# Finer interleaving of the next unit's projection and its evacuation with the mLSTM and RG-LRU units, with the RG-LRU Vector steps reordered

A Trainium2 kernel in raw Bass, reviewed for correctness before it was run.

## The reference

~~~python
import jax, jax.numpy as jnp
from jax import lax
import numpy as np
D_MODEL = 1024
BATCH = 1
SEQ = 1024
DEPTH = 1
PLE_DIM = 256
EPS = 1e-6
RG_WIDTH = 512
RG_BLOCKS = 8
RG_BLOCK_DIM = RG_WIDTH // RG_BLOCKS
RG_CONV = 4
RG_C = 8.0
FOX_HEADS = 8
FOX_HEAD_DIM = 64
FOX_WIDTH = FOX_HEADS * FOX_HEAD_DIM
FOX_QBLOCK = 128
FOX_F_BIAS = 3.0
ML_HEADS = 4
ML_HEAD_DIM = 128
ML_WIDTH = ML_HEADS * ML_HEAD_DIM
ML_CHUNK = 128
ML_F_BIAS = 3.0
MIX_WIDTH = RG_WIDTH + FOX_WIDTH + ML_WIDTH
IN_SIZES = (RG_WIDTH, RG_WIDTH,
            FOX_WIDTH, FOX_WIDTH, FOX_WIDTH, FOX_HEADS, FOX_WIDTH,
            ML_WIDTH, ML_WIDTH, ML_WIDTH, ML_HEADS, ML_HEADS, ML_WIDTH, ML_WIDTH)
IN_WIDTH = sum(IN_SIZES)
kernel_name = "hybrid_rglru_fox_mlstm_parallel_heads"
def rmsnorm(x, g):
    x32 = x.astype(jnp.float32)
    y = x32 * lax.rsqrt(jnp.mean(x32 * x32, axis=-1, keepdims=True) + EPS)
    return (y * g.astype(jnp.float32)).astype(x.dtype)
def rglru(xr, conv_w, conv_b, wa, ba, wx, bx, lam):
    B, S, _ = xr.shape
    xc = lax.conv_general_dilated(xr, conv_w[:, None, :], window_strides=(1,), padding=[(RG_CONV - 1, 0)],
                                  dimension_numbers=("NWC", "WIO", "NWC"), feature_group_count=RG_WIDTH) + conv_b
    xb = xc.reshape(B, S, RG_BLOCKS, RG_BLOCK_DIM)
    r = jax.nn.sigmoid(jnp.einsum('bsnc,ncd->bsnd', xb, wa).reshape(B, S, RG_WIDTH) + ba)
    i = jax.nn.sigmoid(jnp.einsum('bsnc,ncd->bsnd', xb, wx).reshape(B, S, RG_WIDTH) + bx)
    log_a = -RG_C * r.astype(jnp.float32) * jax.nn.softplus(-lam.astype(jnp.float32))
    a = jnp.exp(log_a)
    b = jnp.sqrt(-jnp.expm1(2.0 * log_a)) * (i * xc).astype(jnp.float32)
    def combine(left, right):
        a1, b1 = left
        a2, b2 = right
        return a1 * a2, a2 * b1 + b2
    _, h = lax.associative_scan(combine, (a, b), axis=1)
    return h.astype(xr.dtype)
def forgetting_attention(q, k, v, f_logit, b_f, q_g, k_g):
    B, S, _ = q.shape
    def heads(t):
        return t.reshape(B, S, FOX_HEADS, FOX_HEAD_DIM)
    qh = rmsnorm(heads(q), q_g).astype(jnp.float32).transpose(0, 2, 1, 3)
    kh = rmsnorm(heads(k), k_g).astype(jnp.float32).transpose(0, 2, 1, 3)
    vh = heads(v).astype(jnp.float32).transpose(0, 2, 1, 3)
    log_f = jax.nn.log_sigmoid(f_logit.astype(jnp.float32) + b_f.astype(jnp.float32))
    c = jnp.cumsum(log_f, axis=1).transpose(0, 2, 1)
    scale = FOX_HEAD_DIM ** -0.5
    kpos = jnp.arange(S)
    def block(j):
        start = j * FOX_QBLOCK
        qb = lax.dynamic_slice_in_dim(qh, start, FOX_QBLOCK, axis=2)
        cq = lax.dynamic_slice_in_dim(c, start, FOX_QBLOCK, axis=2)
        s = jnp.einsum('bhqd,bhkd->bhqk', qb, kh) * scale + cq[..., :, None] - c[..., None, :]
        qpos = start + jnp.arange(FOX_QBLOCK)
        mask = kpos[None, :] <= qpos[:, None]
        s = jnp.where(mask, s, -jnp.inf)
        w = jax.nn.softmax(s, axis=-1)
        return jnp.einsum('bhqk,bhkd->bhqd', w, vh)
    outs = lax.map(block, jnp.arange(S // FOX_QBLOCK))
    return outs.transpose(1, 0, 3, 2, 4).reshape(B, S, FOX_WIDTH).astype(q.dtype)
def mlstm(q, k, v, i_logit, f_logit, o_logit, b_i, b_f):
    B, S, _ = q.shape
    NC = S // ML_CHUNK
    def heads(t):
        return t.reshape(B, NC, ML_CHUNK, ML_HEADS, ML_HEAD_DIM).transpose(1, 0, 3, 2, 4).astype(jnp.float32)
    def gates(g, bias):
        g = g.astype(jnp.float32) + bias.astype(jnp.float32)
        return g.reshape(B, NC, ML_CHUNK, ML_HEADS).transpose(1, 0, 3, 2)
    qc = heads(q)
    kc = heads(k) * (ML_HEAD_DIM ** -0.5)
    vc = heads(v)
    ig = gates(i_logit, b_i)
    lf = jax.nn.log_sigmoid(gates(f_logit, b_f))
    causal = jnp.tril(jnp.ones((ML_CHUNK, ML_CHUNK), dtype=bool))
    def step(carry, inp):
        C, n, m = carry
        qt, kt, vt, it, ft = inp
        bcum = jnp.cumsum(ft, axis=-1)
        D = jnp.where(causal, bcum[..., :, None] - bcum[..., None, :] + it[..., None, :], -jnp.inf)
        inter = bcum + m[..., None]
        m_t = jnp.maximum(inter, jnp.max(D, axis=-1))
        sc = jnp.einsum('bhtd,bhsd->bhts', qt, kt) * jnp.exp(D - m_t[..., None])
        w_inter = jnp.exp(inter - m_t)
        num = w_inter[..., None] * jnp.einsum('bhtd,bhde->bhte', qt, C) + jnp.einsum('bhts,bhse->bhte', sc, vt)
        den = w_inter * jnp.einsum('bhtd,bhd->bht', qt, n) + jnp.sum(sc, axis=-1)
        h = num / jnp.maximum(jnp.abs(den), jnp.exp(-m_t))[..., None]
        b_last = bcum[..., -1]
        g = b_last[..., None] - bcum + it
        m_new = jnp.maximum(b_last + m, jnp.max(g, axis=-1))
        wk = jnp.exp(g - m_new[..., None])
        decay = jnp.exp(b_last + m - m_new)
        C_new = decay[..., None, None] * C + jnp.einsum('bhs,bhsd,bhse->bhde', wk, kt, vt)
        n_new = decay[..., None] * n + jnp.einsum('bhs,bhsd->bhd', wk, kt)
        return (C_new, n_new, m_new), h
    init = (jnp.zeros((B, ML_HEADS, ML_HEAD_DIM, ML_HEAD_DIM), jnp.float32),
            jnp.zeros((B, ML_HEADS, ML_HEAD_DIM), jnp.float32),
            jnp.zeros((B, ML_HEADS), jnp.float32))
    _, hs = lax.scan(step, init, (qc, kc, vc, ig, lf))
    h = hs.transpose(1, 0, 3, 2, 4).reshape(B, S, ML_WIDTH)
    return (jax.nn.sigmoid(o_logit.astype(jnp.float32)) * h).astype(q.dtype)
def setup_inputs(seed: int = 0) -> dict:
    key = jax.random.key(seed)
    ks = jax.random.split(key, 20)
    def nrm(k, shape, scale):
        return scale * jax.random.normal(k, shape, jnp.float32)
    u = jax.random.uniform(ks[10], (DEPTH, RG_WIDTH), jnp.float32, minval=0.9, maxval=0.999)
    a0 = u ** (1.0 / RG_C)
    rg_lambda = jnp.log(a0) - jnp.log1p(-a0)
    return {
        "x": nrm(ks[0], (BATCH, SEQ, D_MODEL), 1.0),
        "p": nrm(ks[1], (DEPTH, BATCH, SEQ, PLE_DIM), 1.0),
        "norm_g": 1.0 + nrm(ks[2], (DEPTH, D_MODEL), 0.02),
        "w_in": nrm(ks[3], (DEPTH, D_MODEL, IN_WIDTH), D_MODEL ** -0.5),
        "rg_conv_w": nrm(ks[4], (DEPTH, RG_CONV, RG_WIDTH), RG_CONV ** -0.5),
        "rg_conv_b": nrm(ks[5], (DEPTH, RG_WIDTH), 0.01),
        "rg_wa": nrm(ks[6], (DEPTH, RG_BLOCKS, RG_BLOCK_DIM, RG_BLOCK_DIM), RG_BLOCK_DIM ** -0.5),
        "rg_ba": nrm(ks[7], (DEPTH, RG_WIDTH), 0.01),
        "rg_wx": nrm(ks[8], (DEPTH, RG_BLOCKS, RG_BLOCK_DIM, RG_BLOCK_DIM), RG_BLOCK_DIM ** -0.5),
        "rg_bx": nrm(ks[9], (DEPTH, RG_WIDTH), 0.01),
        "rg_lambda": rg_lambda,
        "fox_b_f": FOX_F_BIAS + nrm(ks[11], (DEPTH, FOX_HEADS), 0.5),
        "fox_q_g": 1.0 + nrm(ks[12], (DEPTH, FOX_HEAD_DIM), 0.02),
        "fox_k_g": 1.0 + nrm(ks[13], (DEPTH, FOX_HEAD_DIM), 0.02),
        "ml_b_i": nrm(ks[14], (DEPTH, ML_HEADS), 0.5),
        "ml_b_f": ML_F_BIAS + nrm(ks[15], (DEPTH, ML_HEADS), 0.5),
        "w_out": nrm(ks[16], (DEPTH, MIX_WIDTH, D_MODEL), (MIX_WIDTH ** -0.5) * ((2 * DEPTH) ** -0.5)),
        "ple_norm_g": 1.0 + nrm(ks[17], (DEPTH, D_MODEL), 0.02),
        "w_ple_gate": nrm(ks[18], (DEPTH, D_MODEL, D_MODEL), D_MODEL ** -0.5),
        "w_ple": nrm(ks[19], (DEPTH, PLE_DIM, D_MODEL), 0.5 * PLE_DIM ** -0.5),
    }
def reference(x, p, norm_g, w_in, rg_conv_w, rg_conv_b, rg_wa, rg_ba, rg_wx, rg_bx, rg_lambda,
              fox_b_f, fox_q_g, fox_k_g, ml_b_i, ml_b_f, w_out, ple_norm_g, w_ple_gate, w_ple):
    splits = np.cumsum(IN_SIZES)[:-1].tolist()
    h = x
    for l in range(DEPTH):
        u = rmsnorm(h, norm_g[l])
        z = jnp.einsum('bsd,de->bse', u, w_in[l])
        (rg_x, rg_gate, fq, fk, fv, ff, f_gate,
         mq, mk, mv, mi, mf, mo, m_gate) = jnp.split(z, splits, axis=-1)
        y_rg = rglru(rg_x, rg_conv_w[l], rg_conv_b[l], rg_wa[l], rg_ba[l], rg_wx[l], rg_bx[l],
                     rg_lambda[l]) * jax.nn.silu(rg_gate)
        y_fox = forgetting_attention(fq, fk, fv, ff, fox_b_f[l], fox_q_g[l], fox_k_g[l]) * jax.nn.silu(f_gate)
        y_ml = mlstm(mq, mk, mv, mi, mf, mo, ml_b_i[l], ml_b_f[l]) * jax.nn.silu(m_gate)
        y = jnp.concatenate([y_rg, y_fox, y_ml], axis=-1)
        h = h + jnp.einsum('bse,ed->bsd', y, w_out[l])
        gate = jax.nn.sigmoid(jnp.einsum('bsd,de->bse', rmsnorm(h, ple_norm_g[l]), w_ple_gate[l]))
        h = h + gate * jnp.einsum('bsp,pd->bsd', p[l], w_ple[l])
    return h
_drawn_inputs = setup_inputs
def setup_inputs(seed=0):
    import zlib
    import numpy as np
    out = dict(_drawn_inputs(seed))
    spreads = {}
    factors = {'rg_conv_b': 4.632,
     'rg_ba': 64.0,
     'rg_bx': 64.0,
     'fox_b_f': 25.064,
     'fox_q_g': 8.0,
     'fox_k_g': 8.0,
     'ml_b_f': 21.477,
     'ple_norm_g': 64.0}
    for name, (base, spread) in spreads.items():
        noise = np.random.default_rng([zlib.crc32(name.encode()), seed]).standard_normal(out[name].shape)
        drawn = base * np.exp(spread * noise) if base else spread * noise
        out[name] = __import__('jax').numpy.asarray(drawn.astype(out[name].dtype))
    for name, factor in factors.items():
        out[name] = (out[name] * factor).astype(out[name].dtype)
    return out
~~~

## The kernel before

This version passed the check below.

Parts that the change does not touch are left out, as marked.

~~~python
from contextlib import ExitStack
import concourse.bass as bass
from concourse import mybir
ALU = mybir.AluOpType
ACT = mybir.ActivationFunctionType
AX_X = mybir.AxisListType.X
F32 = mybir.dt.float32
FR = mybir.dt.float32r
P = 128
S = 1024
D = 1024
KD = D // P
HALF = 512
SB = S // P
PLE = 256
KP = PLE // P
EPS = 1e-6
KB = 1024
RG_W, FOX_W, ML_W = 512, 512, 512
FOX_H, FOX_D = 8, 64
ML_H = 4
CH = 128
NC = S // CH
CV = 130
RG_C = 8.0
NEG = -3.0e38
C_RX, C_RG = 0, 512
C_FQ, C_FK, C_FV, C_FF, C_FG = 1024, 1536, 2048, 2560, 2568
C_MQ, C_MK, C_MV, C_MI, C_MF, C_MO, C_MG = 3080, 3592, 4104, 4616, 4620, 4624, 5136
UNIT = {
# ... lines 31 to 35 left out
TURNS = 4
FIRST = {None: 0, "F": 1, "M": 1 + 4 * 4, "R": 1 + 4 * 4 + 4 * 5}
BEFORE = {"F": 0, "M": 4, "R": 8}
FOX_ROW = RG_W // P
def spread(total, slots):
    return [total * (n + 1) // slots for n in range(slots)]
FOX_LEAD = 32
PARAMS = 14
FA, FD = 13, 8
MA, MD = 16, 21
RA, RD = 9, 11
# ... lines 47 to 56 left out
def hybrid(nc, x, p, norm_g, w_in, conv_w, conv_b, wa, ba, wx, bx, lam, fox_b_f, q_g, k_g, ml_b_i, ml_b_f,
           w_out, ple_g, w_gate, w_ple, out):
    ctx = ExitStack()
    with ctx:
        BASE = 16512
        top = nc.sbuf_usable_end
        arena = ctx.enter_context(nc.sbuf_tensor("arena", [P, (top - BASE - 96) // 4], F32))
# ... lines 64 to 69 left out
        def sem(name):
            return ctx.enter_context(nc.semaphore(name))
# ... lines 72 to 77 left out
        Y = 100 * KB
        yt = at("yt", [P, 12, S], F32, Y)
        Y1, Y2, Y0 = Y, Y + 16 * KB, Y + 32 * KB
        C = Y + 48 * KB
# ... lines 82 to 90 left out
        SC = C + 4096
# ... lines 92 to 119 left out
        SM = S1 + 32 * KB
# ... lines 121 to 137 left out
        ti2 = [at(f"ti{i}", [P, CV], F32, Y0 + 12 * KB + 544 * (5 + i)) for i in range(2)]
        xc, tr, ti, tt, l1, l2, tg = [at(n, [P, S], F32, S1 + 4 * KB * i) for i, n in
                                      enumerate(("xc", "tr", "ti", "tt", "l1", "l2", "tg"))]
        wad = at("wad", [P, 2, P], F32, S1 + 28 * KB)
        rcol = at("rcol", [P, 8], F32, S1 + 35 * KB + 256)
        wo = at("wo", [P, 12, 2, D], FR, 0)
        raw = zst[2:4]
        ysh = [at("ysh0", [P, HALF], FR, 96 * KB), at("ysh1", [P, HALF], FR, SC)]
        ysl = [at("ysl0", [P, HALF], FR, 98 * KB), at("ysl1", [P, HALF], FR, SC + 2 * KB)]
# ... lines 147 to 157 left out
        ps = [ctx.enter_context(nc.psum_tensor(f"ps{i}", [P, 2 * HALF], F32)) for i in range(4)]
# ... lines 159 to 161 left out
        c_dram = nc.dram_tensor("c_scratch", [FOX_H, 2, S], F32).ap()
        g_dram = nc.dram_tensor("g_scratch", [ML_H, S], F32).ap()
        wl_dram = nc.dram_tensor("wl_scratch", [ML_H, NC], F32).ap()
# ... lines 165 to 196 left out
        s_mht = sem("ml_hT")
        s_ra, s_rd, s_rg, s_rw = sem("rg_act"), sem("rg_dve"), sem("rg_gates"), sem("rg_weights_loaded")
        s_rz = sem("rg_weights_cleared")
        s_oh, s_ow = sem("wo_hi"), sem("wo_split")
# ... lines 201 to 251 left out
        def _(g):
# ... lines 253 to 284 left out
            def split(kind, turn):
                for b, (B, slot, _) in enumerate(blocks(kind, turn)):
                    g.wait_ge(s_wd[slot], 16 * uses(kind, turn, b))
                    if not (isinstance(B, int) and B < 3):
                        g.wait_ge(s_z, 2 * (B - 1))
                    g.tensor_tensor(tick[:, 2:3], tick[:, 0:1], tick[:, 1:2], ALU.add)
                    g.tensor_copy(wh[slot][:, :, :], wraw[slot][:, :, :]).then_inc(s_wh, 1)
                    g.wait_ge(s_wh, B)
# ... lines 293 to 299 left out
        def _(pe):
            mm = nc.tensor.matmul
            def z_steps(kind, turn):
                for b, (B, slot, _) in enumerate(blocks(kind, turn)):
                    for half in range(2):
# ... lines 305 to 307 left out
                        for k in range(KD):
# ... lines 309 to 314 left out
                            yield
            def run(steps, n):
                for _ in range(n):
                    if next(steps, 0) == 0:
                        break
            pe.wait_ge(s_id, 2)
# ... lines 321 to 340 left out
            first = z_steps("F", 0)
            run(first, 32)
            pe.wait_ge(s_ga, 10)
            for half in range(2):
# ... lines 345 to 348 left out
                last.then_inc(s_gt, 1)
            run(first, 64)
            def fox(a, kind, turn):
                steps = z_steps(kind, turn)
                total = 16 * len(UNIT[kind])
                run(steps, 6)
                pe.wait_ge(s_unit, a + 1)
                pe.wait_ge(s_gc, 2)
                pe.wait_ge(s_ze, 2 * (FIRST["F"] + 4 * a + 2) + 2)
                for half in range(2):
                    bank = (p_t, p_o)[half]
                    for i in range(4):
                        last = nc.tensor.transpose(bank[:, i * P:(i + 1) * P],
                                                   zst[2][:, (4 * half + i) * P:][:, 0:P], ident[:, :])
                    last.then_inc(s_vt, 1)
                pe.wait_ge(s_hm, 3)
                for n in range(2):
# ... lines 366 to 369 left out
                    last.then_inc(s_ms, 1)
                    run(steps, 3)
                run(steps, min(FOX_LEAD, total) - 12)
                def scores(t):
                    h, i = t // SB, t % SB
# ... lines 375 to 383 left out
                    for c0 in range(0, n, HALF):
                        c1 = min(c0 + HALF, n)
                        o = bank[:, c0:c1]
                        diag = c1 == n
# ... lines 388 to 391 left out
                    last.then_inc(s_sc, 1)
                upto = spread(total - min(FOX_LEAD, total), 16)
                scores(0)
                scores(1)
                for t in range(16):
# ... lines 397 to 399 left out
                    for g in range(groups):
                        n_g = 24 * a + 12 * h + max(0, i - 4) * 2 + min(i, 4) + g
                        if t == 0 and g == 0:
                            pe.wait_ge(s_vl, 2 * a + 2)
                        else:
                            pe.wait_ge(s_pl, n_g)
                        for j in range(4 * g, min(4 * g + 4, i + 1)):
                            last = nc.tensor.transpose(p_t[:, (j % 4) * P:(j % 4 + 1) * P],
                                                       pr[t % 2][:, j * P:(j + 1) * P], ident[:, :])
                        last.then_inc(s_pt, 1)
                        if g == 0 and t + 2 < 16:
                            scores(t + 2)
                    run(steps, upto[t] - (upto[t - 1] if t else 0))
                    n_g += 1
                    pe.wait_ge(s_ph, n_g)
                    pe.wait_ge(s_pl, n_g)
                    if t:
                        pe.wait_ge(s_oa, 16 * a + t)
                    for j in range(i + 1):
                        last = mm(p_o[:, 0:2 * P], vhl[:, j, h, :], pt[:, j, :], start=(j == 0), stop=(j == i))
                    last.then_inc(s_pv, 1)
                run(steps, 100)
            def mlstm(m, kind, turn):
                steps = z_steps(kind, turn)
                total = 16 * len(UNIT[kind])
                done = min(24, total // 2)
                upto = spread(total - done, NC)
                pe.wait_ge(s_unit, 4 + m + 1)
                pe.wait_ge(s_md, MD * m + 1)
                for half in range(2):
                    for i in range(4 * half, 4 * half + 4):
                        last = nc.tensor.transpose(p_s[1][:, i * P:(i + 1) * P], zst[1][:, i * P:(i + 1) * P],
                                                   ident[:, :])
                last.then_inc(s_mkt, 1)
                run(steps, done // 3)
                for half in range(2):
                    bank = (p_t, p_o)[half]
                    for i in range(4):
                        last = nc.tensor.transpose(bank[:, i * P:(i + 1) * P],
                                                   zst[2][:, (4 * half + i) * P:][:, 0:P], ident[:, :])
                    last.then_inc(s_mvt, 1)
                run(steps, done // 3)
                pe.wait_ge(s_ma, MA * m + 2)
                pe.wait_ge(s_md, MD * m + 7)
                for c in range(NC):
                    o = p_s[0][:, c * CH:(c + 1) * CH]
                    cs = slice(c * CH, (c + 1) * CH)
                    mm(o, kth[:, cs], qth[:, cs], start=True, stop=False)
                    mm(o, kth[:, cs], qtl[:, cs], start=False, stop=False)
                    last = mm(o, ktl[:, cs], qth[:, cs], start=False, stop=True)
                    if c % 4 == 3:
                        last.then_inc(s_mst, 1)
                run(steps, done - 2 * (done // 3))
                for c in range(NC):
                    cs = slice(c * CH, (c + 1) * CH)
                    todo = upto[c] - (upto[c - 1] if c else 0)
                    if c == 0:
                        pe.wait_ge(s_md, MD * m + 11)
                        pe.wait_ge(s_ma, MA * m + 13)
# ... lines 459 to 473 left out
                    mm(o, scl[:, cs], vh2[:, c, :], start=False, stop=True).then_inc(s_mx2, 1)
                    run(steps, todo // 2)
                    if c:
                        pe.wait_ge(s_mcl, (NC - 1) * m + c)
# ... lines 478 to 482 left out
                    mm(o, qtl[:, cs], chi[c % 2][:, :], start=False, stop=True).then_inc(s_mi, 1)
                    run(steps, todo - todo // 2)
                pe.wait_ge(s_md, MD * m + 21)
                for i in range(NC):
                    last = nc.tensor.transpose(p_s[0][:, i * P:(i + 1) * P], hn[:, i, 0:P], ident[:, :])
                last.then_inc(s_mht, 1)
                run(steps, 100)
            def rglru(r, kind, turn):
                steps = z_steps(kind, turn)
                run(steps, 8)
                pe.wait_ge(s_unit, 8 + r + 1)
                pe.wait_ge(s_rw, 64 * (r + 1))
                pe.wait_ge(s_rd, RD * r + 4)
                for gate in range(2):
                    for half in range(2):
                        cs = slice(half * HALF, (half + 1) * HALF)
                        last = mm(p_s[gate][:, cs], wad[:, gate, :], xc[:, cs], start=True, stop=True)
                    last.then_inc(s_rg, 1)
                run(steps, 100)
            with pe.Fori(0, TURNS - 1) as a:
                fox(a, "F", a + 1)
# ... lines 504 to 575 left out
        def _(act):
# ... lines 577 to 636 left out
            def save(kind, turn, upto, state, frees=None):
                while state[0] < upto // 8:
                    n = state[0]
                    b, half = n // 2, n % 2
                    B = FIRST[kind] + len(UNIT[kind]) * turn + b
                    act.wait_ge(s_z, 2 * B + half + 1)
                    if half == 0 and frees:
                        act.wait_ge(*frees[b])
                    af(zst[b][:, half * HALF:(half + 1) * HALF], pz[half], ACT.Copy).then_inc(s_ze, 1)
                    state[0] += 1
            st = [0]
            save("F", 0, 32, st)
            act.wait_ge(s_gm, 1)
            act.wait_ge(s_gd, 3)
# ... lines 651 to 671 left out
            act.dma_start(c_dram[:, 1, :], crow[32:40, :].bitcast(F32)).then_inc(s_gw, 16)
            save("F", 0, 64, st)
            def fox(a, kind, turn):
                state = [0]
                total = 16 * len(UNIT[kind])
                frees = [(s_fd, FD * a + 1), (s_fd, FD * a + 2), (s_vt, 2 * a + 2), (s_og, a + 1), (s_ga, 1)]
                act.wait_ge(s_unit, a + 1)
                act.wait_ge(s_gc, 2)
# ... lines 680 to 684 left out
                for n in range(2):
                    act.wait_ge(s_ze, 2 * (FIRST["F"] + 4 * a + n) + 2)
                    af(pr[n][:, :], zst[n][:, :], ACT.Square).then_inc(s_fa, 1)
                act.wait_ge(s_ze, 2 * (FIRST["F"] + 4 * a + 3) + 2)
                af(og[:, :], zst[3][:, :], ACT.Tanh, scale=0.5).then_inc(s_fa, 1)
                for half in range(2):
                    act.wait_ge(s_vt, 2 * a + half + 1)
# ... lines 692 to 700 left out
                act.wait_ge(s_fd, FD * a + 1)
                save(kind, turn, min(8, total), state, frees)
                af(qs[0][0:64, :], rq[0][0:64, :], ACT.Copy).then_inc(s_fa, 1)
                af(qs[1][64:128, :], rq[0][64:128, :], ACT.Copy).then_inc(s_fa, 1)
                act.wait_ge(s_fd, FD * a + 2)
                af(ka[0][0:64, :], rq[1][0:64, :], ACT.Copy).then_inc(s_fa, 1)
                save(kind, turn, min(16, total), state, frees)
                af(ka[1][64:128, :], rq[1][64:128, :], ACT.Copy).then_inc(s_fa, 1)
                af(ka[0][64:128, :], rq[1][0:64, :], ACT.Copy).then_inc(s_fa, 1)
                af(ka[1][0:64, :], rq[1][64:128, :], ACT.Copy).then_inc(s_fa, 1)
                save(kind, turn, min(FOX_LEAD, total), state, frees)
                done = min(FOX_LEAD, total)
                upto = spread(total - done, 16)
                def probs(t):
                    h, i = t // SB, t % SB
# ... lines 716 to 722 left out
                for t in range(16):
                    h, i = t // SB, t % SB
                    for g in range(i // 4 + 1):
                        n_g = 24 * a + ngroups(t) + g
                        act.wait_ge(s_pt, n_g + 1)
                        if g == 0 and t:
                            act.wait_ge(s_pv, 16 * a + t)
                        j0, j1 = 4 * g, min(4 * g + 4, i + 1)
                        af(pt[:, j0:j1, 0:P], p_t[:, 0:(j1 - j0) * P].rearrange("p (j q) -> p j q", q=P), ACT.Copy)\
                            .then_inc(s_ph, 1)
# ... lines 733 to 736 left out
                        act.wait_ge(s_ot, 16 * a + t)
                    hi, lo = (slice(0, 64), slice(64, 128)) if h == 0 else (slice(64, 128), slice(0, 64))
                    af(oc[hi, :], p_o[lo, 0:2 * P], ACT.Copy).then_inc(s_oc, 1)
                    save(kind, turn, done + upto[t], state, frees)
            def mlstm(m, kind, turn):
                state = [0]
                total = 16 * len(UNIT[kind])
                done = min(24, total // 2)
                upto = spread(total - done, NC)
                frees = [(s_md, MD * m + 6), (s_md, MD * m + 11), (s_mvt, 2 * m + 2), (s_md, MD * m + 17),
                         (s_md, MD * m + 17)]
                B0 = FIRST["M"] + 5 * m
                act.wait_ge(s_unit, 4 + m + 1)
                act.dma_start(eg[:, :, :].rearrange("p c t -> p (c t)"),
                              g_dram[bass.ds(m, 1), :].broadcast_to([P, S])).then_inc(s_mg, 16)
                act.dma_start(dec[:, :], wl_dram[bass.ds(m, 1), :].broadcast_to([P, NC])).then_inc(s_mg, 16)
                act.wait_ge(s_ze, 2 * B0 + 2)
                af(qth[:, :], zst[0][:, :], ACT.Copy).then_inc(s_ma, 1)
                act.wait_ge(s_md, MD * m + 1)
                af(kth[:, :], zst[1][:, :], ACT.Copy).then_inc(s_ma, 1)
                for half in range(2):
                    act.wait_ge(s_mvt, 2 * m + half + 1)
                    af(vh2[:, 4 * half:4 * half + 4, 0:P], (p_t, p_o)[half].rearrange("p (c e) -> p c e", e=P),
                       ACT.Copy).then_inc(s_ma, 1)
                act.wait_ge(s_mg, 32 * (m + 1))
                act.wait_ge(s_md, MD * m + 2)
                for c in range(NC):
                    af(eg[:, c, :], eg[:, c, :], ACT.Exp, bias=ucol[:, c, 0:1], scale=-1.0).then_inc(s_ma, 1)
                act.wait_ge(s_md, MD * m + 10)
                af(kwh[:, :, :].rearrange("p c d -> p (c d)"), zst[1][:, :], ACT.Copy).then_inc(s_ma, 1)
                act.wait_ge(s_md, MD * m + 14)
                af(sch[:, :], eg[:, :, :].rearrange("p c t -> p (c t)"), ACT.Copy).then_inc(s_ma, 1)
                act.wait_ge(s_ze, 2 * (B0 + 4) + 2)
                af(zst[3][:, :], zst[3][:, :], ACT.Tanh, scale=0.5).then_inc(s_ma, 1)
                af(yt[:, bass.ds(4 + m, 1), :].rearrange("p o s -> p (o s)"), zst[4][:, :], ACT.Tanh, scale=0.5)\
                    .then_inc(s_ma, 1)
                save(kind, turn, done, state, frees)
                for c in range(NC):
                    if c < NC - 1:
                        act.wait_ge(s_mc, (NC - 1) * m + c + 1)
                        if c > 0:
                            act.wait_ge(s_mi, NC * m + c)
                        af(chi[(c + 1) % 2][:, :], cf[:, :], ACT.Copy).then_inc(s_mch, 1)
                    act.wait_ge(s_mi, NC * m + c + 1)
                    if c > 1:
                        act.wait_ge(s_mh, NC * m + c - 1)
                    af(ti2[c % 2][:, :], (p_t, p_o)[c % 2][:, 0:CV], ACT.Identity, scale=ucol[:, c, 2:3])\
                        .then_inc(s_mt, 1)
                    save(kind, turn, done + upto[c], state, frees)
                save(kind, turn, total, state, frees)
            def loads(n, b):
                return 8 * (n - b) + 16
            def rows(grp, n, b, weights=None):
                first = isinstance(n, int) and n == 0
                if grp == 0:
                    if first:
                        act.wait_ge(s_z, 90)
                        act.wait_ge(s_rd, RD * (TURNS - 1) + 4)
                    act.wait_ge(s_od[b], loads(n, b))
                    af(wo[:, bass.ds(n, 1), 0, :].rearrange("p o d -> p (o d)"), raw[b][:, :], ACT.Copy)\
                        .then_inc(s_oh, 1)
                if isinstance(n, int) and n == 11:
                    act.wait_ge(s_unit, 13)
                if not (isinstance(n, int) and n < 2) or grp:
                    act.wait_ge(s_om, n + (12 * grp - 1))
                af(ysh[b][:, :], yt[:, bass.ds(n, 1), grp * HALF:(grp + 1) * HALF].rearrange("p o s -> p (o s)"),
                   ACT.Copy).then_inc(s_yh, 1)
                if weights:
                    act.wait_ge(s_od[b], loads(n + 10, b))
                    to = wo[:, bass.ds(n - 2, 1), 0, :].rearrange("p o d -> p (o d)")
                    if weights == "gate":
                        act.wait_ge(s_pg, n - 1)
                        af(to, raw[b][:, :], ACT.Identity, scale=pcol[:, b:b + 1]).then_inc(s_oh, 1)
                    else:
                        af(to, raw[b][:, :], ACT.Copy).then_inc(s_oh, 1)
            def rglru(r, kind, turn):
                state = [0]
                total = 16 * len(UNIT[kind])
                B0 = FIRST["R"] + 2 * r
                frees = [(s_rd, RD * r + 4), (s_rd, RD * r + 11)]
                act.wait_ge(s_unit, 8 + r + 1)
                act.wait_ge(s_rz, 1)
                for gate, w in enumerate((wa, wx)):
                    for b in range(2):
                        act.dma_start(wad[64 * b:64 * b + 64, gate, 64 * b:64 * b + 64],
                                      w[0, bass.ds(2 * r + b, 1), :, :].rearrange("o c d -> (o c) d")).then_inc(s_rw, 16)
                act.wait_ge(s_ze, 2 * B0 + 4)
                act.wait_ge(s_rd, RD * r + 1)
                af(xc[:, :], zst[0][:, :], ACT.Identity, bias=rcol[:, 4:5], scale=rcol[:, 3:4]).then_inc(s_ra, 1)
                af(tg[:, :], zst[1][:, :], ACT.Tanh, scale=0.5).then_inc(s_ra, 1)
                if kind is None:
                    rows(0, 0, 0)
                save(kind, turn, min(8, total), state, frees)
                for gate, o in enumerate((tr, ti)):
                    act.wait_ge(s_rg, 2 * r + gate + 1)
                    af(o[:, :], p_s[gate][:, :], ACT.Tanh, bias=rcol[:, 5 + gate:6 + gate], scale=0.5)\
                        .then_inc(s_ra, 1)
                if kind is None:
                    rows(0, 1, 1)
                act.wait_ge(s_rd, RD * r + 5)
                af(tt[:, :], tr[:, :], ACT.Tanh).then_inc(s_ra, 1)
                act.wait_ge(s_ra, RA * r + 5)
                af(tr[:, :], tr[:, :], ACT.Exp, scale=-1.0).then_inc(s_ra, 1)
                act.wait_ge(s_rd, RD * r + 6)
                af(l1[:, :], tt[:, :], ACT.Ln, scale=2.0).then_inc(s_ra, 1)
                af(l2[:, :], tt[:, :], ACT.Ln, bias=prm[:, 53:54]).then_inc(s_ra, 1)
                if kind is None:
                    rows(0, 2, 0)
                act.wait_ge(s_rd, RD * r + 7)
                af(l1[:, :], l1[:, :], ACT.Exp, scale=0.5).then_inc(s_ra, 1)
                save(kind, turn, total, state, frees)
            with act.Fori(0, TURNS - 1) as a:
                fox(a, "F", a + 1)
            fox(TURNS - 1, "M", 0)
            with act.Fori(0, TURNS - 1) as a:
                mlstm(a, "M", a + 1)
            mlstm(TURNS - 1, "R", 0)
            with act.Fori(0, TURNS - 1) as a:
                rglru(a, "R", a + 1)
            rglru(TURNS - 1, None, 0)
            rows(0, 3, 1)
            with act.Fori(2, 5) as n:
                rows(0, 2 * n, 0)
                rows(0, 2 * n + 1, 1)
            rows(0, 10, 0)
            rows(0, 11, 1)
            rows(1, 0, 0)
            rows(1, 1, 1)
            with act.Fori(1, 5) as n:
                rows(1, 2 * n, 0, "gate")
                rows(1, 2 * n + 1, 1, "gate")
            rows(1, 10, 0, "ple")
            rows(1, 11, 1, "ple")
# ... lines 870 to 909 left out
        def _(dve):
# ... lines 911 to 941 left out
            dve.wait_ge(s_lam, 1)
            small(v.tensor_scalar(t(1), t(0), 1.0, None, ALU.add))
            dve.wait_ge(s_lam, 2)
            small(v.tensor_scalar(t(1), t(1), -1.0, None, ALU.add))
            small(v.tensor_scalar(t(3), t(1), 0.0, None, ALU.is_equal))
            small(v.tensor_tensor(t(1), t(1), t(3), ALU.add))
            small(v.tensor_tensor(t(2), t(2), t(3), ALU.add))
            small(v.reciprocal(t(4), t(1)))
            small(v.tensor_tensor(t(2), t(2), t(4), ALU.mult))
            small(v.tensor_tensor(t(2), t(2), t(0), ALU.mult))
            small(v.tensor_scalar(t(3), prm[:, 44:48], -1.0, 0.0, ALU.mult, ALU.max))
            small(v.tensor_tensor(t(2), t(2), t(3), ALU.add))
            small(v.tensor_scalar(prm[:, 44:48], t(2), RG_C / 2, None, ALU.mult))
            dve.wait_ge(s_ga, 5)
            v.scalar_tensor_tensor(lf[0:96, :], xb[0:96, :], 0.0, ex[0:96, :], ALU.min, ALU.subtract)\
                .then_inc(s_gd, 1)
            dve.wait_ge(s_gd, 1)
# ... lines 959 to 962 left out
            dve.wait_ge(s_ze, 2)
            v.scalar_tensor_tensor(ar[64:68, :], ar[64:68, :], gcol[64:68, 1:2], nb[64:68, :], ALU.add, ALU.add)\
                .then_inc(s_gd, 1)
            last_of = lambda t: t[64:68, :].rearrange("p (c t) -> p c t", t=CH)[:, :, CH - 1]
# ... lines 967 to 969 left out
            dve.wait_ge(s_gd, 4)
            v.tensor_tensor_scan(gr[64:68, :], dl[64:68, :], ar[64:68, :], 0.0, ALU.add, ALU.max).then_inc(s_gd, 1)
            dve.wait_ge(s_gd, 5)
            v.tensor_tensor(mc[64:68, 1:NC], last_of(gr)[:, 0:NC - 1], last_of(nb)[:, 0:NC - 1], ALU.subtract)\
# ... lines 974 to 981 left out
            def fox(a):
# ... lines 983 to 990 left out
                dve.wait_ge(s_fa, FA * a + 3)
                v.scalar_tensor_tensor(og[:, :], og[:, :], 1.0, zst[3][:, :], ALU.add, ALU.mult).then_inc(s_og, 1)
                for n, g in ((0, 54), (1, 49)):
                    dve.wait_ge(s_fa, FA * a + 6 + n)
                    v.scalar_tensor_tensor(rq[n][:, :], zst[n][:, :], prm[:, g:g + 1], rq[n][:, :], ALU.mult, ALU.mult)\
                        .then_inc(s_fd, 1)
                dve.wait_ge(s_fd, FD * a + 2)
# ... lines 998 to 1025 left out
                for t in range(16):
                    h, i = t // SB, t % SB
                    for g in range(i // 4 + 1):
                        n_g = 24 * a + ngroups(t) + g
                        dve.wait_ge(s_ph, n_g + 1)
                        j0, j1 = 4 * g, min(4 * g + 4, i + 1)
                        v.tensor_tensor(pt[:, j0:j1, P:], p_t[:, 0:(j1 - j0) * P].rearrange("p (j q) -> p j q", q=P),
                                        pt[:, j0:j1, 0:P], ALU.subtract).then_inc(s_pl, 1)
# ... lines 1034 to 1040 left out
                    dve.wait_ge(s_oc, 16 * a + t + 1)
                    v.tensor_tensor(oc[hi, :], p_o[hi, 0:2 * P], oc[hi, :], ALU.add).then_inc(s_oa, 1)
                    dve.wait_ge(s_oa, 16 * a + t + 1)
                    v.tensor_tensor(ot[hi, i * P:(i + 1) * P], oc[hi, 0:P], oc[hi, P:], ALU.add).then_inc(s_ot, 1)
                dve.wait_ge(s_ot, 16 * a + 16)
                dve.wait_ge(s_og, a + 1)
                v.scalar_tensor_tensor(yt[:, bass.ds(a, 1), :].rearrange("p o s -> p (o s)"), ot[:, :], 0.5,
                                       og[:, :], ALU.mult, ALU.mult).then_inc(s_unit, 1)
            def mlstm(m):
# ... lines 1050 to 1053 left out
                dve.wait_ge(s_ze, 2 * (B0 + 1) + 2)
                v.tensor_scalar(zst[1][:, :], zst[1][:, :], CH ** -0.5, None, ALU.mult).then_inc(s_md, 1)
                v.tensor_copy(ucol[:, :, :], cols[:, :, :, bass.ds(m, 1)].rearrange("p c q o -> p c (q o)"))\
                    .then_inc(s_md, 1)
# ... lines 1058 to 1060 left out
                dve.wait_ge(s_ma, MA * m + 1)
                v.tensor_tensor(qtl[:, :], zst[0][:, :], qth[:, :], ALU.subtract).then_inc(s_md, 1)
                dve.wait_ge(s_ma, MA * m + 2)
                v.tensor_tensor(ktl[:, :], zst[1][:, :], kth[:, :], ALU.subtract).then_inc(s_md, 1)
                for half in range(2):
                    dve.wait_ge(s_ma, MA * m + 3 + half)
# ... lines 1067 to 1069 left out
                dve.wait_ge(s_md, MD * m + 7)
                v.tensor_tensor(zst[1][:, :].rearrange("p (c d) -> p c d", d=P), p_s[1][:, :].rearrange(
                    "p (c d) -> p c d", d=P), bc(ucol[:, :, 3], P), ALU.mult).then_inc(s_md, 1)
                dve.wait_ge(s_ma, MA * m + 13)
                v.tensor_tensor(kwl[:, :, :].rearrange("p c d -> p (c d)"), zst[1][:, :],
                                kwh[:, :, :].rearrange("p c d -> p (c d)"), ALU.subtract).then_inc(s_md, 1)
                v.scalar_tensor_tensor(eg[:, :, :], eg[:, :, :], 1.0, tri[:, :].unsqueeze(1).broadcast_to([P, NC, CH]),
                                       ALU.min, ALU.mult).then_inc(s_md, 1)
                dve.wait_ge(s_md, MD * m + 12)
                for half in range(2):
# ... lines 1080 to 1084 left out
                dve.wait_ge(s_ma, MA * m + 16)
                v.scalar_tensor_tensor(zst[4][:, :], yrow, 1.0, zst[4][:, :], ALU.add, ALU.mult).then_inc(s_md, 1)
                dve.wait_ge(s_md, MD * m + 16)
                v.scalar_tensor_tensor(yrow, zst[3][:, :], 1.0, zst[4][:, :], ALU.add, ALU.mult).then_inc(s_md, 1)
                for c in range(NC):
                    if c < NC - 1:
# ... lines 1091 to 1093 left out
                        v.scalar_tensor_tensor(cf[:, :], cf[:, :], dec[:, c:c + 1], p_s[1][:, (c % 2) * HALF:][:, 0:CV],
                                               ALU.mult, ALU.add).then_inc(s_mc, 1)
                        dve.wait_ge(s_mch, (NC - 1) * m + c + 1)
                        v.tensor_tensor(clo[(c + 1) % 2][:, :], cf[:, :], chi[(c + 1) % 2][:, :], ALU.subtract)\
                            .then_inc(s_mcl, 1)
                    dve.wait_ge(s_mx2, NC * m + c + 1)
                    dve.wait_ge(s_mt, NC * m + c + 1)
                    v.tensor_tensor(hn[:, c, :], ti2[c % 2][:, :], p_s[0][:, (c % 2) * HALF:][:, 0:CV], ALU.add)\
                        .then_inc(s_mh, 1)
                dve.wait_ge(s_mh, NC * (m + 1))
# ... lines 1104 to 1123 left out
                    w = wo[:, bass.ds(n - 2, 1), :, :].rearrange("p o j d -> p (o j) d")
                    if weights == "gate":
                        dve.wait_ge(s_pg, n - 1)
                        v.scalar_tensor_tensor(w[:, 1, :], raw[b][:, :], pcol[:, b:b + 1], w[:, 0, :], ALU.mult,
                                               ALU.subtract).then_inc(s_ow, 1)
                    else:
                        v.tensor_tensor(w[:, 1, :], raw[b][:, :], w[:, 0, :], ALU.subtract).then_inc(s_ow, 1)
            def ple_column(n, b):
                if not (isinstance(n, int) and n < 4):
                    dve.wait_ge(s_ow, n + 9)
                v.tensor_copy(pcol[:, b:b + 1], prm[:, 8:16][:, bass.ds(n - 2, 1)]).then_inc(s_pg, 1)
            def rglru(r, last=False):
                stt = v.scalar_tensor_tensor
                dve.wait_ge(s_unit, 8 + r + 1)
                v.tensor_copy(rcol[:, :], prm[:, 16:48].rearrange("p (q k) -> p q k", k=4)[:, :, bass.ds(r, 1)]
                              .rearrange("p q o -> p (q o)")).then_inc(s_rd, 1)
                dve.wait_ge(s_ra, RA * r + 1)
                for j in range(1, 4):
                    if j > 1:
                        dve.wait_ge(s_rd, RD * r + j)
                    stt(xc[:, j:], zst[0][:, 0:S - j], rcol[:, 3 - j:4 - j], xc[:, j:], ALU.mult, ALU.add)\
                        .then_inc(s_rd, 1)
                if last:
                    rows(0, 0, 0)
                dve.wait_ge(s_ra, RA * r + 3)
                v.tensor_scalar(tr[:, :], tr[:, :], 1.0, rcol[:, 7:8], ALU.add, ALU.mult).then_inc(s_rd, 1)
                if last:
                    rows(0, 1, 1)
                dve.wait_ge(s_ra, RA * r + 6)
                v.tensor_scalar(tt[:, :], tt[:, :], 1e-18, None, ALU.max).then_inc(s_rd, 1)
                dve.wait_ge(s_ra, RA * r + 8)
                v.tensor_tensor(l1[:, :], l1[:, :], l2[:, :], ALU.subtract).then_inc(s_rd, 1)
                stt(xc[:, :], ti[:, :], 1.0, xc[:, :], ALU.add, ALU.mult).then_inc(s_rd, 1)
                if last:
                    rows(0, 2, 0)
                dve.wait_ge(s_rd, RD * r + 8)
                dve.wait_ge(s_ra, RA * r + 9)
                stt(xc[:, :], xc[:, :], 0.5, l1[:, :], ALU.mult, ALU.mult).then_inc(s_rd, 1)
                dve.wait_ge(s_rd, RD * r + 9)
                v.tensor_tensor_scan(ti[:, :], tr[:, :], xc[:, :], 0.0, ALU.mult, ALU.add).then_inc(s_rd, 1)
                stt(tg[:, :], tg[:, :], 1.0, zst[1][:, :], ALU.add, ALU.mult).then_inc(s_rd, 1)
                dve.wait_ge(s_rd, RD * r + 11)
                stt(yt[:, bass.ds(8 + r, 1), :].rearrange("p o s -> p (o s)"), ti[:, :], 0.5, tg[:, :], ALU.mult,
                    ALU.mult).then_inc(s_unit, 1)
            dve.wait_ge(s_gm, 5)
            v.memset(qb[0][64:66, :].bitcast(F32), 1.0).then_inc(s_on, 1)
            v.memset(qb[1][0:2, :].bitcast(F32), 1.0).then_inc(s_on, 1)
            with dve.Fori(0, TURNS - 1) as a:
                fox(a)
            fox(TURNS - 1)
            dve.wait_ge(s_unit, 5)
            v.memset(vh2[:, :, P:P + 1].bitcast(F32), 1.0).then_inc(s_mone, 1)
            v.memset(vh2[:, :, P + 1:CV].bitcast(F32), 0.0).then_inc(s_mone, 1)
            v.memset(vl2[:, :, P:CV].bitcast(F32), 0.0).then_inc(s_mone, 1)
            with dve.Fori(0, TURNS - 1) as a:
                mlstm(a)
            mlstm(TURNS - 1)
            dve.wait_ge(s_unit, 9)
            v.memset(wad[:, :, :], 0.0).then_inc(s_rz, 1)
            with dve.Fori(0, TURNS - 1) as a:
                rglru(a)
            rglru(TURNS - 1, last=True)
            def save_h(i):
                dve.wait_ge(s_hx, 16 * SB)
                if i % 4 < 3:
                    dve.wait_ge(s_ob, 3 * (i // 4) + i % 4 + 1)
                else:
                    dve.wait_ge(s_om, 12 * (i // 4 + 1))
                v.tensor_tensor(ht[:, i, :], ht[:, i, :], ps[i % 4][:, :], ALU.add).then_inc(s_h, 1)
            rows(0, 3, 1)
            with dve.Fori(2, 5) as n:
# ... lines 1195 to 1223 left out
            def final(i, b):
                h = ht[:, bass.ds(i, 1), :].rearrange("p o d -> p (o d)")
                dve.wait_ge(s_th, i + 1)
                dve.wait_ge(s_gt2, 2 * i + 2)
                v.scalar_tensor_tensor(th[b][:, :], th[b][:, :], 1.0, ps[3][:, :], ALU.add, ALU.mult).then_inc(s_t1, 1)
                dve.wait_ge(s_t1, i + 1)
                v.scalar_tensor_tensor(h, th[b][:, :], 0.5, h, ALU.mult, ALU.add).then_inc(s_fin, 1)
            lows(0, 0)
            lows(1, 1)
# ... lines 1233 to 1240 left out
_INS = ["x", "p", "norm_g", "w_in", "rg_conv_w", "rg_conv_b", "rg_wa", "rg_ba", "rg_wx", "rg_bx", "rg_lambda",
        "fox_b_f", "fox_q_g", "fox_k_g", "ml_b_i", "ml_b_f", "w_out", "ple_norm_g", "w_ple_gate", "w_ple"]
def kernel(**inputs):
# ... lines 1244 to 1248 left out
    for name in _INS:
        a = _np.ascontiguousarray(inputs[name])
        arrays[f"in_{name}"] = a
        args.append(nc.dram_tensor(f"in_{name}", a.shape, mybir.dt.from_np(a.dtype), kind="ExternalInput").ap())
    args.append(nc.dram_tensor("out_0", (1, S, D), F32, kind="ExternalOutput").ap())
# ... lines 1254 to 1257 left out
~~~

## The change

The input projection of the next unit runs on TensorE in the gaps of the current unit, and ScalarE copies its results out of two PSUM halves. The change starts that projection earlier in the mLSTM unit and spreads the ScalarE copies through the mLSTM and RG-LRU units, so that TensorE waits less for a free half. In RG-LRU the gate product on `tg` moves ahead of the recurrence so that `zst[1]` is released at the fifth Vector step instead of the eleventh. The `s_rd` thresholds after it are renumbered to match.

~~~diff
--- before.py
+++ after.py
@@ -423,16 +423,17 @@
                 steps = z_steps(kind, turn)
                 total = 16 * len(UNIT[kind])
                 done = min(24, total // 2)
                 upto = spread(total - done, NC)
+                run(steps, 4)
                 pe.wait_ge(s_unit, 4 + m + 1)
                 pe.wait_ge(s_md, MD * m + 1)
                 for half in range(2):
                     for i in range(4 * half, 4 * half + 4):
                         last = nc.tensor.transpose(p_s[1][:, i * P:(i + 1) * P], zst[1][:, i * P:(i + 1) * P],
                                                    ident[:, :])
                 last.then_inc(s_mkt, 1)
-                run(steps, done // 3)
+                run(steps, done // 3 - 4)
                 for half in range(2):
                     bank = (p_t, p_o)[half]
                     for i in range(4):
                         last = nc.tensor.transpose(bank[:, i * P:(i + 1) * P],
@@ -757,12 +758,14 @@
                 for half in range(2):
                     act.wait_ge(s_mvt, 2 * m + half + 1)
                     af(vh2[:, 4 * half:4 * half + 4, 0:P], (p_t, p_o)[half].rearrange("p (c e) -> p c e", e=P),
                        ACT.Copy).then_inc(s_ma, 1)
+                save(kind, turn, min(8, total), state, frees)
                 act.wait_ge(s_mg, 32 * (m + 1))
                 act.wait_ge(s_md, MD * m + 2)
                 for c in range(NC):
                     af(eg[:, c, :], eg[:, c, :], ACT.Exp, bias=ucol[:, c, 0:1], scale=-1.0).then_inc(s_ma, 1)
+                save(kind, turn, min(16, total), state, frees)
                 act.wait_ge(s_md, MD * m + 10)
                 af(kwh[:, :, :].rearrange("p c d -> p (c d)"), zst[1][:, :], ACT.Copy).then_inc(s_ma, 1)
                 act.wait_ge(s_md, MD * m + 14)
                 af(sch[:, :], eg[:, :, :].rearrange("p c t -> p (c t)"), ACT.Copy).then_inc(s_ma, 1)
@@ -812,9 +815,9 @@
             def rglru(r, kind, turn):
                 state = [0]
                 total = 16 * len(UNIT[kind])
                 B0 = FIRST["R"] + 2 * r
-                frees = [(s_rd, RD * r + 4), (s_rd, RD * r + 11)]
+                frees = [(s_rd, RD * r + 4), (s_rd, RD * r + 5)]
                 act.wait_ge(s_unit, 8 + r + 1)
                 act.wait_ge(s_rz, 1)
                 for gate, w in enumerate((wa, wx)):
                     for b in range(2):
@@ -832,18 +835,20 @@
                     af(o[:, :], p_s[gate][:, :], ACT.Tanh, bias=rcol[:, 5 + gate:6 + gate], scale=0.5)\
                         .then_inc(s_ra, 1)
                 if kind is None:
                     rows(0, 1, 1)
-                act.wait_ge(s_rd, RD * r + 5)
+                act.wait_ge(s_rd, RD * r + 6)
                 af(tt[:, :], tr[:, :], ACT.Tanh).then_inc(s_ra, 1)
                 act.wait_ge(s_ra, RA * r + 5)
                 af(tr[:, :], tr[:, :], ACT.Exp, scale=-1.0).then_inc(s_ra, 1)
-                act.wait_ge(s_rd, RD * r + 6)
+                save(kind, turn, min(16, total), state, frees)
+                act.wait_ge(s_rd, RD * r + 7)
                 af(l1[:, :], tt[:, :], ACT.Ln, scale=2.0).then_inc(s_ra, 1)
                 af(l2[:, :], tt[:, :], ACT.Ln, bias=prm[:, 53:54]).then_inc(s_ra, 1)
                 if kind is None:
                     rows(0, 2, 0)
-                act.wait_ge(s_rd, RD * r + 7)
+                save(kind, turn, min(24, total), state, frees)
+                act.wait_ge(s_rd, RD * r + 8)
                 af(l1[:, :], l1[:, :], ACT.Exp, scale=0.5).then_inc(s_ra, 1)
                 save(kind, turn, total, state, frees)
             with act.Fori(0, TURNS - 1) as a:
                 fox(a, "F", a + 1)
@@ -1144,8 +1149,9 @@
                     stt(xc[:, j:], zst[0][:, 0:S - j], rcol[:, 3 - j:4 - j], xc[:, j:], ALU.mult, ALU.add)\
                         .then_inc(s_rd, 1)
                 if last:
                     rows(0, 0, 0)
+                stt(tg[:, :], tg[:, :], 1.0, zst[1][:, :], ALU.add, ALU.mult).then_inc(s_rd, 1)
                 dve.wait_ge(s_ra, RA * r + 3)
                 v.tensor_scalar(tr[:, :], tr[:, :], 1.0, rcol[:, 7:8], ALU.add, ALU.mult).then_inc(s_rd, 1)
                 if last:
                     rows(0, 1, 1)
@@ -1155,14 +1161,13 @@
                 v.tensor_tensor(l1[:, :], l1[:, :], l2[:, :], ALU.subtract).then_inc(s_rd, 1)
                 stt(xc[:, :], ti[:, :], 1.0, xc[:, :], ALU.add, ALU.mult).then_inc(s_rd, 1)
                 if last:
                     rows(0, 2, 0)
-                dve.wait_ge(s_rd, RD * r + 8)
+                dve.wait_ge(s_rd, RD * r + 9)
                 dve.wait_ge(s_ra, RA * r + 9)
                 stt(xc[:, :], xc[:, :], 0.5, l1[:, :], ALU.mult, ALU.mult).then_inc(s_rd, 1)
-                dve.wait_ge(s_rd, RD * r + 9)
+                dve.wait_ge(s_rd, RD * r + 10)
                 v.tensor_tensor_scan(ti[:, :], tr[:, :], xc[:, :], 0.0, ALU.mult, ALU.add).then_inc(s_rd, 1)
-                stt(tg[:, :], tg[:, :], 1.0, zst[1][:, :], ALU.add, ALU.mult).then_inc(s_rd, 1)
                 dve.wait_ge(s_rd, RD * r + 11)
                 stt(yt[:, bass.ds(8 + r, 1), :].rearrange("p o s -> p (o s)"), ti[:, :], 0.5, tg[:, :], ALU.mult,
                     ALU.mult).then_inc(s_unit, 1)
             dve.wait_ge(s_gm, 5)
~~~

## The check

The check is the build for the chip, then a run in the instruction-level simulator with its race detector on. The run must end, and the outputs must be finite and agree with the reference within bounds. The ways it can end:

A. it passes
B. a data race: two accesses to the same memory (SBUF, PSUM or DRAM) that nothing orders, a PSUM bank conflict among them
C. a semaphore race: a wait that different increments can meet, or an increment or clear that is not ordered with a wait and can change what the wait sees
D. deadlock or hang: instructions wait on each other for ever, whether the build finds the cycle, the simulator stops, or the run times out
E. NaN or inf turns up in an output or on the way
F. wrong values: finite, but they differ from the reference by more than the check allows
G. a read of memory that was never written or still holds another tile's data, or an access out of bounds
H. the build refuses the kernel: no space, an operand or instruction that the hardware rules do not allow, or a check of the builder such as low-precision accumulation
I. the chip stops the program with an error

## The review, before the run

**mLSTM, TensorE.** `run(steps, 4)` followed by `run(steps, done // 3 - 4)` gives 4+4 for "M" (`done` = 24) and 4+1 for "R" (`done` = 16), so the totals are unchanged. The early steps write a projection half that an earlier `save` of the preceding unit has already emptied. `fox` and `rglru` also start steps before their `s_unit` wait.

**mLSTM, ScalarE.**
- The new `save(..., min(8, total), ...)` needs eight TensorE steps and `s_md` at `MD * m + 6`.
- For "M", eight steps are done before the V transposes. For "R", 5+5 = 10 are done right after them.
- By the thresholds, `MD * m + 6` is `qtl`, which needs only `s_ma` +1, already given. It is also the last Vector read of `zst[0]`.
- The save to 16 needs sixteen steps. "M" has 4+4+8 before its next wait. "R" reaches sixteen after the score matmuls, which need only `s_ma` +2 and `s_md` +7.
- Neither save depends on a later ScalarE instruction, so no cycle forms.
- `s_ma` still counts 16 per trip, and `s_ze` still rises in order from one engine.

**RG-LRU counts.** The new Vector order is `rcol` 1, convolution 2–4, `tg` 5, `tr` 6, `tt` 7, `l1` 8, first `xc` product 9, second 10, scan 11. `RD` = 11 still holds.
- ScalarE waits for +6 before `tt`, +7 before the logarithms and +8 before the final exponential. Each matches its producer.
- Vector waits for +9, +10 and +11 also match. TensorE's +4 is still the last convolution step.
- `frees` at +4 and +5 covers the Vector reads of `zst[0]` and `zst[1]`. ScalarE's own earlier reads are behind waits too: `s_rd` +4 follows Vector's wait for `s_ra` +1, the read of `zst[0]`, and ScalarE waits for `s_ra` +5 before it writes `zst[1]`.
- The saves to 16 and 24 wait on steps that TensorE reaches in `run(steps, 100)`. Step 16 needs the first half emptied, which the save to 8 does. With kind `None`, taking its unit as empty, the saves do nothing.

**The moved product.** This place deserves the least trust. `stt(tg[:, :], tg[:, :], 1.0, zst[1][:, :], ALU.add, ALU.mult)` reads and overwrites `tg`. ScalarE produces `tg` with `af(tg[:, :], zst[1][:, :], ACT.Tanh, scale=0.5).then_inc(s_ra, 1)`, the second `s_ra` increment of the trip, so the consumer needs `RA * r + 2`.

Ahead of the new position Vector has waited only for `dve.wait_ge(s_ra, RA * r + 1)`, which is the `xc` activation. The waits inside the convolution loop are on Vector's own `s_rd`. `dve.wait_ge(s_ra, RA * r + 3)` comes one line after the product. In the old position the product stood behind `RA * r + 9`, which covered the tanh.

With r = 0, ScalarE can have `s_ra` = 1 and still be writing `tg`. Vector then runs three convolution steps and the product without looking at `s_ra` again. No return path orders the pair: ScalarE's next Vector wait is `s_rd` +4, which precedes the product, and it sits after the tanh in ScalarE's queue.

The same gap exists for r = 1 and 2. On the last trip `rows(0, 0, 0)` lies between and may give an order through the weight semaphores, but the three looped trips have nothing of the kind.

`zst[1]` itself is safe: ScalarE waits for `s_ze` at `2 * B0 + 4` before the `xc` activation, so +1 implies that both halves are written.

Three Vector passes over about 1024 fp32 elements should outlast one tanh of the same length, so the values would probably be right in simulated time. A detector that works from semaphore order would still report the write against the read and the overwrite. The Trainium skill's big-picture page says that engines run independently and synchronise only through semaphores, so the expected duration is no ordering.

**Numerics and build.** No operand shape, dtype or formula changes. The product gives the same value in either position.

Chances: A 9%, B 84%, C 2%, D 2%, E 0.5%, F 1%, G 1%, H 0.25%, I 0.25%.

Forecast: B.

## The result

The version failed with a data race.

~~~text
RaceCondition: Single-core race (core 0)
READ(tg_137) without proper synchronization with prior op WRITE(tg_137) which is Activation instruction #584, but this READ is only synchronized with Activation instructions through #583.
Prior Instruction I-5342 : ACT Activation out=[dt.float32@tg_137_set:[[1024, 128], [1, 1024]]] in=[dt.float32@zst1_71_set:[[1024, 128], [1, 1024]], 0, 0.5, 0] func=ActivationFunctionType.Tanh  update:S[rg_act]++1
Current Instruction I-6775 : DVE TensorScalarPtr out=[dt.float32@tg_137_set:[[1024, 128], [1, 1024]]] in=[dt.float32@tg_137_set:[[1024, 128], [1, 1024]], 1, dt.float32@zst1_71_set:[[1024, 128], [1, 1024]]] op0=AluOpType.add reverse0=False op1=AluOpType.mult reverse1=False apply_transpose=False is_tensor_scalar_addr=False is_scalar_tensor_tensor=True is_tensor_tensor_scan=False negate_second_output=False  update:S[rg_dve]++1
~~~

## The repair

A later version passed the same check. Against the failing version:

~~~diff
--- before.py
+++ after.py
@@ -1144,18 +1144,19 @@
                               .rearrange("p q o -> p (q o)")).then_inc(s_rd, 1)
                 dve.wait_ge(s_ra, RA * r + 1)
                 for j in range(1, 4):
                     if j > 1:
                         dve.wait_ge(s_rd, RD * r + j)
                     stt(xc[:, j:], zst[0][:, 0:S - j], rcol[:, 3 - j:4 - j], xc[:, j:], ALU.mult, ALU.add)\
                         .then_inc(s_rd, 1)
                 if last:
                     rows(0, 0, 0)
+                dve.wait_ge(s_ra, RA * r + 2)
                 stt(tg[:, :], tg[:, :], 1.0, zst[1][:, :], ALU.add, ALU.mult).then_inc(s_rd, 1)
                 dve.wait_ge(s_ra, RA * r + 3)
                 v.tensor_scalar(tr[:, :], tr[:, :], 1.0, rcol[:, 7:8], ALU.add, ALU.mult).then_inc(s_rd, 1)
                 if last:
                     rows(0, 1, 1)
                 dve.wait_ge(s_ra, RA * r + 6)
                 v.tensor_scalar(tt[:, :], tt[:, :], 1e-18, None, ALU.max).then_inc(s_rd, 1)
                 dve.wait_ge(s_ra, RA * r + 8)
                 v.tensor_tensor(l1[:, :], l1[:, :], l2[:, :], ALU.subtract).then_inc(s_rd, 1)
~~~

## Why

**The fault.** The change moved `stt(tg[:, :], tg[:, :], 1.0, zst[1][:, :], ALU.add, ALU.mult).then_inc(s_rd, 1)` from behind the scan to a place right after the convolution steps. The wait that covered it did not move with it.

The product reads `tg` and writes its result over it. ScalarE produces `tg` with `af(tg[:, :], zst[1][:, :], ACT.Tanh, scale=0.5).then_inc(s_ra, 1)`.

ScalarE's `s_ra` increments in one trip are:
- `xc` 1 and `tg` 2;
- the gates `tr` and `ti` 3 and 4;
- the `tt` tanh 5 and the exponential of `tr` 6;
- the two logarithms 7 and 8;
- the final exponential 9.

The nine agree with `RA` = 9. A reader of `tg` therefore needs `RA * r + 2`.

In the old order the product stood behind `dve.wait_ge(s_ra, RA * r + 9)`, which covered all nine without naming the tanh. In the new order the last `s_ra` wait before it is `dve.wait_ge(s_ra, RA * r + 1)`. The waits in the convolution loop are on `s_rd`, Vector's own semaphore. `dve.wait_ge(s_ra, RA * r + 3)` would have been enough, but it stands one line after the product.

**The message.** It names a READ of `tg_137` by a Vector `TensorScalarPtr` with add and mult and with `zst1_71` as second tensor, which updates `rg_dve`. That is the moved product. The prior write is the Tanh from `zst1_71` with scale 0.5, which updates `rg_act`.

The read is "only synchronized with Activation instructions through #583", while the Tanh is #584. The activation directly before the Tanh in ScalarE's code is the `xc` one, the one that `RA * r + 1` waits for. The order is one increment short.

The overwrite of `tg` by the same instruction has the same gap. The message reports the read.

**The repair.** It adds one line, `dve.wait_ge(s_ra, RA * r + 2)`, directly before the product. Every `s_ra` increment shown comes from ScalarE in program order. The value 2 within the trip is reached only when the Tanh has completed, so the wait orders both the read and the overwrite behind it. This cures the fault; it does not merely silence the check.

The wait cannot lock up. Within the trip, before the Tanh, ScalarE waits on Vector's `s_rd` only for `RD * r + 1`, which Vector gives at the start of the trip. Its waits there on `s_unit` and `s_rz` are for values that Vector itself has waited for or given by then, and `s_ze` is raised by ScalarE's own earlier copies. The repaired version passed.

The repair touches nothing else. The early `run(steps, 4)`, the extra `save` calls in `mlstm` and `rglru`, the entry `(s_rd, RD * r + 5)` in `frees` and the renumbered `s_rd` waits are all in the version that passed. They are not the cause.

**What is not settled.** The message does not say which trip raised it. On the last trip `rows(0, 0, 0)` stands between the convolution and the product, and the part of its Vector side that runs there is left out above, so it is open whether that trip had an order by other means. No values from the failing version are shown, so the run does not say whether Vector ever read an unfinished `tg`.

## On a chip

It is a real hazard on a chip: the Trainium skill's big-picture page says that engines run in parallel, synchronise only through semaphores, and that unsynchronised access to the same memory is a hazard, so a late Tanh would let the product use old `tg` values or be overwritten. By the review's estimate three Vector passes leave the Tanh time to finish, but the skill's page on ScalarE activation LUTs puts a switch of table set at about 2.7 µs, which could use up that margin if one fell between the `xc` activation and the Tanh. Whether one falls there is not shown, and nothing was run on a chip.

## The review in hindsight

The review named the fault and the right letter. The deciding step was to count `tg` as "the second `s_ra` increment of the trip" and to hold that against the one wait ahead of the new place: "Vector has waited only for `dve.wait_ge(s_ra, RA * r + 1)`". It also saw that the old position was covered by `RA * r + 9`, and that the `RA * r + 3` wait comes one line too late. The tool's #583 and #584 show the same shortfall of one.

Its check of the `s_rd` numbers was right as well, since the repair leaves them all as they were. It went on past that check: a renumbering that is consistent on Vector's semaphore says nothing about ScalarE's.

One weak spot did not affect the forecast. "Three Vector passes over about 1024 fp32 elements should outlast one tanh of the same length" leaves out a possible table load between the `xc` activation and the Tanh. The review did not rest its choice on that estimate.

## What to carry to other kernels

When an instruction moves earlier in its engine's queue, list every operand it reads or overwrites, and find for each the producer's increment and a wait before the new place that covers it, directly or through another engine's wait; for an operand it overwrites, look for the earlier readers' increments as well. The old place may have been covered by a later, larger wait that served another operand. Renumbering the semaphore that the moved instruction increments does not check the semaphores it depends on. An expected duration is no substitute for a wait.
